# A change to a kernel

A Trainium2 kernel in raw Bass. Each change is traced through the code before it is run; then its result is given, and at the end why.

## The inputs

From the reference program:

~~~python
D_MODEL = 1024
BATCH = 1
SEQ = 512
DEPTH = 1
MIX_WIDTH = D_MODEL
CONV_WIDTH = MIX_WIDTH // 2
CONV_GROUPS = 8
CONV_K = 3
MLSTM_HEADS = 4
MLSTM_V_DIM = (MIX_WIDTH - CONV_WIDTH) // MLSTM_HEADS
MLSTM_QK_DIM = MLSTM_V_DIM // 2
CHUNK = 128
D_FF = 2816
FFN_RESIDUAL_SCALE = 0.5
EPS = 1e-6
NEG_INF = -1e30
IN_SIZES = (CONV_WIDTH, CONV_WIDTH, CONV_WIDTH,
            MLSTM_HEADS * MLSTM_QK_DIM, MLSTM_HEADS * MLSTM_QK_DIM,
            MLSTM_HEADS * MLSTM_V_DIM, MLSTM_HEADS * MLSTM_V_DIM,
            2 * MLSTM_HEADS, 2 * MLSTM_HEADS)
W_IN_COLS = sum(IN_SIZES)
N_HEADS = 16
HEAD_DIM = D_MODEL // N_HEADS
D_ATTN = N_HEADS * HEAD_DIM
BLOCK_Q = 128
SB_SCALE = HEAD_DIM ** -0.5
POOL_WINDOWS = (2, 4, 8, 16)
N_POOL_GROUPS = len(POOL_WINDOWS)
D_POOL = D_MODEL
POOL_GROUP_DIM = D_POOL // N_POOL_GROUPS
SPLITS = (D_ATTN, D_ATTN, D_ATTN, D_ATTN, D_POOL, D_POOL, D_MODEL, D_MODEL)
IN_COLS = sum(SPLITS)
_drawn_inputs = setup_inputs
def setup_inputs(seed=0):
    out = dict(first_inputs(seed))
    for name, value in second_inputs(seed + 1).items():
        if name != "x":
            out[name + "_2"] = value
    return out
def setup_inputs(seed=0):
    import zlib
    import numpy as np
    out = dict(_drawn_inputs(seed))
    spreads = {}
    factors = {'conv_b': 4.475,
     'gate_i_bias': 8.0,
     'mlstm_norm': 3.189,
     'norm_ffn2_post': 3.614,
     'norm_gain_2': 8.0,
     'b_ada_2': 8.0,
     'pool_scale_2': 8.0}
    for name, (base, spread) in spreads.items():
        noise = np.random.default_rng([zlib.crc32(name.encode()), seed]).standard_normal(out[name].shape)
        drawn = base * np.exp(spread * noise) if base else spread * noise
        out[name] = __import__('jax').numpy.asarray(drawn.astype(out[name].dtype))
    for name, factor in factors.items():
        out[name] = (out[name] * factor).astype(out[name].dtype)
    return out
~~~

## The kernel

This version passes the check below. Parts that the changes do not touch are left out, as marked.

~~~python
import concourse.bass as bass
from concourse import mybir
from contextlib import ExitStack
fp32 = mybir.dt.float32
f32r = mybir.dt.float32r
bf16 = mybir.dt.bfloat16
ALU = mybir.AluOpType
ACT = mybir.ActivationFunctionType
P = 128
T = 512
TB = T // P
D = 1024
KD = D // P
FF = 2816
KF = FF // P
SLOT = 2048
# ... lines 17 to 22 stand in the diff
CONV = 512
QO, KO, VO, OO, GO = 3 * CONV, 3 * CONV + 256, 3 * CONV + 512, 3 * CONV + 1024, 3 * CONV + 1536
# ... lines 25 to 27 left out
NFI = 2 * FF // CB
NFO = KF // 2
S_F1I = 0
S_F1O = S_F1I + NFI
S_MIX = S_F1O + NFO
S_MO = S_MIX + 12
S_F2I = S_MO + 4
S_F2O = S_F2I + NFI
S_ATT = S_F2O + NFO
S_POOL = S_ATT + 2 * PAIRS
S_FIN = S_POOL + 9
S_OUT = S_FIN + 16
S_END = S_OUT + 4
# ... lines 41 to 57 left out
        self.engine, self.sem, self.base, self.n, self.i, self.per = engine, sem, 0, 0, None, 0
# ... lines 59 to 63 left out
    def link(self, instruction):
        self.n += 1
        at = self.base + self.n
        if self.i is not None:
            at = self.i * self.per + at
        instruction.then_inc(self.sem, 1)
        self.engine.wait_ge(self.sem, at)
def program(nc, a, out):
    with ExitStack() as ctx:
        keep = ctx
        def sb(name, shape, dt=fp32, where=None):
            return (where or keep).enter_context(nc.sbuf_tensor(name, shape, dt))
        def sem(name):
            return ctx.enter_context(nc.semaphore(name))
        xT = sb("xT", [P, KD, T])
        ah = sb("ah", [P, KD, T], f32r)
        al = sb("al", [P, KD, T], f32r)
        raw = [sb(f"raw{i}", [P, SLOT]) for i in range(2)]
        wh = [sb(f"wh{i}", [P, SLOT], f32r) for i in range(2)]
# ... lines 83 to 88 stand in the diff
        maskF = sb("maskF", [P, P])
        maskB = sb("maskB", [P, P])
        identb = sb("identb", [P, P], bf16)
        maskS = sb("maskS", [P, P], bf16)
        zero1 = sb("zero1", [P, 1])
        par_rows = sb("par_rows", [P, P])
        par = sb("par", [P, P])
# ... lines 96 to 98 left out
        mod = sb("mod", [P, 24])
        gmod = sb("gmod", [P, KD])
        cT = sb("cT", [P, TB, 64])
        invc = sb("invc", [P, 4, 16])
        h7 = sb("h7", [P, T])
# ... lines 104 to 109 stand in the diff
            ada = sb("ada", [P, 3 * D], where=phase)
        with ExitStack() as phase:
            xtok = sb("xtok", [P, TB, D], where=phase)
# ... lines 113 to 118 stand in the diff
            Nm = sb("Nm", [P, 4, T], where=phase)
            mrow = sb("mrow", [64, T], where=phase)
            erow = sb("erow", [64, T], where=phase)
# ... lines 122 to 124 left out
            kS = sb("kS", [P, T], where=phase)
            cgS = sb("cgS", [P, 2, T], where=phase)
            ux = sb("ux", [P, 2, T + 2], where=phase)
# ... lines 128 to 139 stand in the diff
            gah = sb("gah", [P, KD, T], f32r, where=phase)
            gal = sb("gal", [P, KD, T], f32r, where=phase)
            with ExitStack() as inner:
# ... lines 143 to 168 left out
        ps = ctx.enter_context(nc.psum_tensor("ps", [P, 8, T], fp32))
        raw_full = [sem(f"raw_full{i}") for i in range(2)]
        hi_done, lo_done = sem("hi_done"), sem("lo_done")
# ... lines 172 to 180 stand in the diff
        h7_done = sem("h7_done")
        sc_done, ada_in, ada_step, ada_mm, mod_done = sem("sc_done"), sem("ada_in"), sem("ada_step"), sem("ada_mm"), sem("mod_done")
        act_self, dve_self, pool_self = sem("act_self"), sem("dve_self"), sem("pool_self")
        gpad, gw_hi, gw_lo, gate_mm = sem("gpad"), sem("gw_hi"), sem("gw_lo"), sem("gate_mm")
        z_done, abs_done, ln_done, rows_done, erow_done = sem("z_done"), sem("abs_done"), sem("ln_done"), sem("rows_done"), sem("erow_done")
# ... lines 186 to 189 left out
        y_done = sem("y_done")
        att_init = sem("att_init")
        q_mm, sig_done, w_done, t_mm, thi_done, tlo_done = sem("q_mm"), sem("sig_done"), sem("w_done"), sem("t_mm"), sem("thi_done"), sem("tlo_done")
        v_mm, vhi_done, vlo_done, pv_mm, ga_done, gah_done, gal_done = sem("v_mm"), sem("vhi_done"), sem("vlo_done"), sem("pv_mm"), sem("ga_done"), sem("gah_done"), sem("gal_done")
        qe_done, ke_done, ve_done, sz_done, zs_done = sem("qe_done"), sem("ke_done"), sem("ve_done"), sem("sz_done"), sem("zs_done")
# ... lines 195 to 201 stand in the diff
        col, n_par = {}, 0
        for name, rows in vectors:
            col[name] = n_par
            n_par += rows
        def pcol(name, k):
            return par[:, col[name] + k:col[name] + k + 1]
# ... lines 208 to 224 left out
        def _(sp):
# ... lines 226 to 234 left out
            def ffn(base_in, w_in, base_out, w_out):
                with sp.Fori(0, NFI // 2) as i:
                    gate, up = sp.snap(i * CB), sp.snap(i * CB + FF)
                    sp.wait_ge(lo_done, i * 2 + max(base_in - 1, 0))
                    load(base_in, w_in[:, :, bass.ds(gate, CB)])
                    sp.wait_ge(lo_done, i * 2 + base_in)
                    load(base_in + 1, w_in[:, :, bass.ds(up, CB)])
                with sp.Fori(0, NFO // 2) as i:
                    chunk = [sp.snap(i * 4), sp.snap(i * 4 + 2)]
                    for j in range(2):
                        sp.wait_ge(lo_done, i * 2 + (base_out + j - 1))
                        load(base_out + j, w_out[:, bass.ds(chunk[j], 2), :])
                sp.wait_ge(lo_done, base_out + NFO - 2)
                load(base_out + NFO - 1, w_out[:, 2 * (NFO - 1):2 * NFO, :])
# ... lines 249 to 275 left out
            with sp.Fori(1, 5) as c:
                at = [sp.snap(c * CB + (c0 - CB)) for c0 in (6 * D, 0, 7 * D, 0)]
                for j, w in enumerate((WHI, WBA, WHI, WBB)):
                    sp.wait_ge(lo_done, c * 4 + (S_FIN + j - 5))
                    load(S_FIN + j, w[:, :, bass.ds(at[j], CB)])
# ... lines 281 to 290 stand in the diff
            landed[n] = landed.get(n - 2, 0) + 16 * (2 if n in double else 1)
        @block.gpsimd
        def _(pool):
            chain = Chain(pool, pool_self)
# ... lines 295 to 314 left out
            with pool.Fori(0, 3 * KD) as j:
# ... lines 316 to 321 left out
                chain.link(nc.gpsimd.tensor_tensor(ada_raw[:, 0:2, :], ada_raw[:, 0:2, :], ada_raw[:, 2:4, :], ALU.add))
                nc.gpsimd.tensor_tensor(ada[:, bass.ds(j * P, P)], ada_raw[:, 0, :], ada_raw[:, 1, :],
                                        ALU.add).then_inc(ada_step, 1)
# ... lines 325 to 331 stand in the diff
            nc.gpsimd.memset(gl[:].bitcast(fp32), 0.0).then_inc(gpad, 1)
            pool.wait_ge(slot_used, S_ATT)
# ... lines 334 to 345 left out
        for s in MSLOTS:
# ... lines 347 to 353 stand in the diff
        def _(act):
            chain = Chain(act, act_self)
            at = 0
            for name, rows in vectors:
                act.dma_start(par_rows[at:at + rows, :], flat(a[name]).rearrange("(r p) -> r p", p=P)).then_inc(par_in, 16)
# ... lines 359 to 366 left out
            def hi(n, i=0):
                step = landed[n] - landed[n - 2] if n >= 2 else 16
                act.wait_ge(raw_full[n % 2], i * step + landed[n])
# ... lines 370 to 414 stand in the diff
                        unit(j + 2, i)
# ... lines 416 to 434 stand in the diff
                act.wait_ge(wk_mm, work[0])
                source = ps[:, 4 + (work[0] - 1) % 2, :]
                nc.scalar.activation(target, source if view is None else view(source), ACT.Copy, scale=scale).then_inc(wk_free, 1)
            n_slot = 0
            for step in MIXER:
# ... lines 440 to 493 left out
                elif kind == "hn":
# ... lines 495 to 499 left out
                    nc.scalar.activation(tt[:, h, :], tt[:, h, :], ACT.Sqrt).then_inc(hsr_done, 1)
            act.wait_ge(slot_used, S_MO)
# ... lines 502 to 514 stand in the diff
                if kind == "Q":
# ... lines 516 to 521 left out
                elif kind == "V":
                    act.wait_ge(v_mm, r + 1)
                    act.wait_ge(pv_mm, r * 2)
                    bank = ps[:, 6, :].rearrange("p (b d) -> p b d", d=P)
# ... lines 526 to 606 left out
            for j in range(4):
                act.wait_ge(mg_done, j + 1)
# ... lines 609 to 674 stand in the diff
                        unit(j + 2, i)
# ... lines 676 to 694 stand in the diff
                last = nc.vector.tensor_tensor(gl[:, :, cols], gw[:, :, HEADS * q:HEADS * q + HEADS],
# ... lines 696 to 701 stand in the diff
                if kind == "slot":
                    p, what = step[1:]
                    b = 2 * (n_slot % 2)
                    lo(S_MIX + n_slot + 2)
                    n_slot += 1
                    if what == "hc":
# ... lines 708 to 711 left out
                        for tap in (1, 0, 2):
# ... lines 713 to 718 left out
                            chain.link(last)
                    elif what == "bg":
                        dve.wait_ge(slot_used, S_MIX + n_slot)
# ... lines 722 to 728 stand in the diff
                elif kind == "rows":
                    dve.wait_ge(z_done, 1)
                    nc.vector.scalar_tensor_tensor(lrow, zrow, -1.0, zrow, ALU.mult, ALU.min).then_inc(abs_done, 1)
# ... lines 732 to 769 left out
                elif kind == "hn":
# ... lines 771 to 777 left out
                    nc.vector.tensor_tensor(yT[:, 4 + head, :], dt_[:], sgo[:, h, :], ALU.mult).then_inc(y_done, 1)
            for j in range(4):
# ... lines 780 to 792 stand in the diff
                if kind == "Q":
# ... lines 794 to 800 left out
                elif kind == "V":
                    dve.wait_ge(vhi_done, r + 1)
                    bank = ps[:, 6, :].rearrange("p (b d) -> p b d", d=P)
# ... lines 804 to 895 left out
            with dve.Fori(0, 4) as c:
                for j in range(4):
# ... lines 898 to 905 left out
                    elif j == 3:
# ... lines 907 to 910 left out
                        nc.vector.tensor_tensor(mg[:, bass.ds(c * 2, 2), :], m1[:], m2[:], ALU.add).then_inc(mg_done, 1)
            for j in range(4):
                dve.wait_ge(rhi_done, R_OUT + j + 1)
                nc.vector.tensor_tensor(al[:, 2 * j:2 * j + 2, :], mg[:, 2 * j:2 * j + 2, :], ah[:, 2 * j:2 * j + 2, :].bitcast(fp32),
# ... lines 915 to 928 stand in the diff
                nc.tensor.matmul(bank, w[0], m[0], start=start, stop=False)
                nc.tensor.matmul(bank, w[0], m[1], start=False, stop=False)
# ... lines 931 to 945 stand in the diff
                pe.wait_ge(rlo_done, ready)
                for kk in range(2):
                    for c in blocks:
                        if kk == 0 and before:
                            before(c)
                        at = slice(kk * D + c * P, kk * D + (c + 1) * P)
# ... lines 952 to 1001 stand in the diff
                if work[0] > 2:
                    pe.wait_ge(wk_free, work[0] - 2)
                return ps[:, 4 + (work[0] - 1) % 2, :]
            n_slot = 0
            for step in MIXER:
                kind = step[0]
# ... lines 1008 to 1023 stand in the diff
                    for b in range(TB):
                        last = nc.tensor.transpose(bank[:, b * 64:(b + 1) * 64], crow[:, b * P:(b + 1) * P], ident[0:64, 0:64])
# ... lines 1026 to 1046 left out
                elif kind == "mm":
# ... lines 1048 to 1052 left out
                    order = range(TB) if d == 0 else range(TB - 1, -1, -1)
# ... lines 1054 to 1058 left out
                elif kind == "hn":
                    p, h = step[1:]
                    pe.wait_ge(hsq_done, 2 * p + h + 1)
# ... lines 1062 to 1074 stand in the diff
                    i = step[2]
                    idx, n = 4 * h + i, (i + 1) * P
# ... lines 1077 to 1080 left out
                    bank, d = ps[:, 4 + idx % 2, :], slice(DK * h, DK * h + DK)
# ... lines 1082 to 1109 left out
                def steps(k):
                    for step in ATT_STEPS.get(8 * j + k, []):
                        att_step(step, r)
# ... lines 1113 to 1145 left out
            with pe.Fori(0, 4) as c:
                for j, moving in enumerate(((ah, al), (gah, gal), (ah, al), (dh, dl))):
# ... lines 1148 to 1154 left out
                    if j == 3:
# ... lines 1156 to 1171 stand in the diff
    from concourse import mybir as m
# ... lines 1173 to 1182 left out
~~~

## The check

Each version is built for the chip and then run in the instruction-level simulator with its race detector on. The run must end, and the outputs must be finite and agree with the reference within bounds. A version can fail by a data race, a semaphore race, a deadlock, NaN or inf, wrong values, a read of memory that it has not written, or a refusal by the build. The simulator fills memory that was never written with NaN and refuses most reads of bytes that still belong to an earlier tile.

## Change 1, to the kernel above

~~~diff
--- before.py
+++ after.py
@@ -17,6 +17,7 @@
 CB = SLOT // KD
 EPS = 1e-6
 NEG = -1e30
+ORDER = [7, 6, 4, 0, 1, 2, 3, 5]
 HEADS = 4
 DK = 64
 DV = 128
@@ -83,6 +84,9 @@
         wl = [sb(f"wl{i}", [P, SLOT], f32r) for i in range(2)]
         sq = sb("sq", [P, 2, T])
         rstd = sb("rstd", [P, T])
+        r4 = sb("r4", [P, TB])
+        diag = sb("diag", [P, TB, P])
+        scrap = sb("scrap", [P, 4])
         tt = sb("tt", [P, 2, T])
         ident = sb("ident", [P, P])
         ones = sb("ones", [P, P])
@@ -104,6 +108,7 @@
         with ExitStack() as phase:
             hid = sb("hid", [P, KF, T], where=phase)
             sg = sb("sg", [P, 2, T], where=phase)
+            gt = sb("gt", [P, 2, T], where=phase)
             rh = sb("rh", [P, 2, 2, T], f32r, where=phase)
             rl = sb("rl", [P, 2, 2, T], f32r, where=phase)
             ada_raw = sb("ada_raw", [P, KD, P], where=phase)
@@ -113,6 +118,9 @@
         with ExitStack() as phase:
             outS = sb("outS", [P, TB, D], where=phase)
         with ExitStack() as phase:
+            with ExitStack() as inner:
+                gh = sb("gh", [P, KD, P], f32r, where=inner)
+                gl = sb("gl", [P, KD, P], f32r, where=inner)
             E = sb("E", [P, 2, TB, T], where=phase)
             Sx = sb("Sx", [P, TB, T], where=phase)
             Mb = sb("Mb", [P, 4, T], where=phase)
@@ -128,12 +136,8 @@
             ct = sb("ct", [P, 2, T], where=phase)
             sgo = sb("sgo", [P, 2, T], where=phase)
             hs = sb("hs", [P, 2, T], where=phase)
-            dg = sb("dg", [P, TB, P], where=phase)
-            with ExitStack() as inner:
-                gh = sb("gh", [P, KD, P], f32r, where=inner)
-                gl = sb("gl", [P, KD, P], f32r, where=inner)
             yT = sb("yT", [P, KD, T], where=phase)
-        dt_ = h7
+        dt_, dg = h7, diag
         zrow, lrow = E[:, 0, 0, :], E[:, 0, 1, :]
         frow, brow, crow = E[0:64, 0, 2, :], E[0:64, 0, 3, :], E[0:64, 1, 0, :]
         with ExitStack() as phase:
@@ -172,9 +176,12 @@
         slot_used = sem("slot_used")
         x_in, par_in = sem("x_in"), sem("par_in")
         const_done, par_cols, par_ready = sem("const_done"), sem("par_cols"), sem("par_ready")
-        xt_mm, xt_free = sem("xt_mm"), sem("xt_free")
+        xt_mm = sem("xt_mm")
         x_ready = sem("x_ready")
         sq_done, sum_acc, var_done, rstd_done = sem("sq_done"), sem("sum_acc"), sem("var_done"), sem("rstd_done")
+        diag_done, rb_done = sem("diag_done"), sem("rb_done")
+        bank_done = sem("bank_done")
+        gt_done, ut_done = sem("gt_done"), sem("ut_done")
         t_done, ah_done, a_ready = sem("t_done"), sem("ah_done"), sem("a_ready")
         silu_done, hid_ready = sem("silu_done"), sem("hid_ready")
         rhi_done, rlo_done = sem("rhi_done"), sem("rlo_done")
@@ -195,7 +202,7 @@
         u_in, zsig, zb_done, d_done, dhi_done, dlo_done = sem("u_in"), sem("zsig"), sem("zb_done"), sem("d_done"), sem("dhi_done"), sem("dlo_done")
         pw_mm, yb_t, ybh_done, ybl_done = sem("pw_mm"), sem("yb_t"), sem("ybh_done"), sem("ybl_done")
         sm_done, m_done, mg_done = sem("sm_done"), sem("m_done"), sem("mg_done")
-        ot_mm, ot_done, out_done = sem("ot_mm"), sem("ot_done"), sem("out_done")
+        ot_mm, ota_done, otv_done, out_done = sem("ot_mm"), sem("ota_done"), sem("otv_done"), sem("out_done")
         vectors = [("norm_ffn1_pre", 8), ("norm_ffn1_post", 8), ("norm_mix_pre", 8), ("norm_mix_post", 8),
                    ("norm_ffn2_pre", 8), ("norm_ffn2_post", 8), ("norm_gain_2", 8), ("final_gain_2", 8),
                    ("c_2", 8), ("b_ada_2", 24), ("pool_scale_2", 8), ("conv_w", 12), ("conv_b", 4), ("mlstm_norm", 4)]
@@ -281,10 +288,13 @@
             for j in range(4):
                 sp.wait_ge(lo_done, S_OUT + j - 1)
                 load(S_OUT + j, WHO[:, 2 * j:2 * j + 2, :])
-            sp.wait_ge(ot_done, KD)
-            for b in range(TB):
-                sp.dma_start(out[0, b * P:(b + 1) * P, :], outS[:, b, :]).then_inc(out_done, 16)
-            sp.wait_ge(out_done, 16 * TB)
+            view = out.rearrange("o (b p) c -> p (o b) c", p=P)
+            half = slice(0, D // 2), slice(D // 2, D)
+            sp.wait_ge(ota_done, 3)
+            sp.wait_ge(otv_done, 5)
+            for c in half:
+                sp.dma_start(view[:, :, c], outS[:, :, c]).then_inc(out_done, 16)
+            sp.wait_ge(out_done, 16 * 2)
         double = {S_MIX + j for j, s in enumerate(MSLOTS) if s[2] == "qk"} | set(range(S_ATT, S_POOL + 2))
         landed = {}
         for n in range(S_END):
@@ -325,7 +335,6 @@
                 pool.wait_ge(ada_step, j + 1)
             chain.leave(3 * KD)
             pool.wait_ge(slot_used, S_MIX)
-            pool.wait_ge(ada_mm, 1)
             nc.gpsimd.memset(gh[:].bitcast(fp32), 0.0)
             nc.gpsimd.memset(ux[:, :, 0:1], 0.0)
             nc.gpsimd.memset(ux[:, :, T + 1:T + 2], 0.0)
@@ -347,7 +356,11 @@
             tally[s[2] in DVE_EVAC] += 1
             evacuated.append((pf_dve if s[2] in DVE_EVAC else pf_act, tally[s[2] in DVE_EVAC]))
         R_F1, R_MO, R_F2, R_OUT = 0, NFO, NFO + 4, 2 * NFO + 4
-        LAST = [7, 0, 1, 2, 3, 4, 5, 6]
+        def whole(o, last, j):
+            return (bank_done, 7 * o + j + 1) if j < 7 else (slot_used, last + 1)
+        T_OF = {1: 0, 2: 1, 3: 2, 5: 3, 6: 4, 7: 5}
+        OUT_ORDER = ORDER[1:] + ORDER[:1]
+        OUT_ACT, OUT_DVE = [1, 4, 7], [0, 2, 3, 5, 6]
         def span(direction, b):
             return (b * P, T) if direction == 0 else (0, (b + 1) * P)
         @block.scalar
@@ -370,45 +383,59 @@
                 if n >= 2:
                     act.wait_ge(slot_used, i * 2 + (n - 1))
                 nc.scalar.activation(wh[n % 2][:], raw[n % 2][:], ACT.Copy).then_inc(hi_done, 1)
-            def squares(stage, ready, order=range(KD), banks=False):
-                for j, k in enumerate(order):
+            def squares(stage, ready, banks=False):
+                for j, k in enumerate(ORDER):
                     ready(j, k)
                     if 8 * stage + j >= 2:
                         act.wait_ge(sum_acc, 8 * stage + j - 1)
                     source = xT[:, k, :] if not banks else ps[:, k, :] if k < 7 else h7[:]
                     nc.scalar.activation(sq[:, j % 2, :], source, ACT.Square).then_inc(sq_done, 1)
+            def root(stage):
                 act.wait_ge(var_done, stage + 1)
-                nc.scalar.activation(rstd[:], rstd[:], ACT.Sqrt).then_inc(rstd_done, 1)
+                nc.scalar.activation(r4[:], r4[:], ACT.Sqrt).then_inc(rstd_done, 1)
+            def load_root(n):
+                nc.scalar.activation(scrap[:, n:n + 1], zero1[:], ACT.Sqrt)
             def pre_norm(stage, pre, x_stage, shift=False):
                 squares(stage, lambda j, k: act.wait_ge(x_ready, 8 * x_stage + j + 1))
-                for k in range(KD):
-                    act.wait_ge(t_done, 8 * stage + k + 1)
+                root(stage)
+                for j, k in enumerate(ORDER):
+                    act.wait_ge(t_done, 8 * T_OF[stage] + j + 1)
                     if shift:
-                        nc.scalar.activation(ah[:, k, :], tt[:, k % 2, :], ACT.Identity, bias=mod[:, k:k + 1]).then_inc(ah_done, 1)
+                        nc.scalar.activation(ah[:, k, :], tt[:, j % 2, :], ACT.Identity, bias=mod[:, k:k + 1]).then_inc(ah_done, 1)
                     else:
-                        nc.scalar.activation(ah[:, k, :], tt[:, k % 2, :], ACT.Copy).then_inc(ah_done, 1)
-            def post_norm(stage, last):
+                        nc.scalar.activation(ah[:, k, :], tt[:, j % 2, :], ACT.Copy).then_inc(ah_done, 1)
+            def scaled_hi(pre, x_stage, gain):
+                for j, k in enumerate(ORDER):
+                    act.wait_ge(x_ready, 8 * x_stage + j + 1)
+                    nc.scalar.activation(ah[:, k, :], xT[:, k, :], ACT.Copy, scale=pcol(gain, k)).then_inc(ah_done, 1)
+            def post_norm(stage, o, last):
+                load_root(o)
                 def ready(j, k):
-                    if j == 0:
-                        act.wait_ge(slot_used, last + 1)
                     if k == 7:
-                        act.wait_ge(h7_done, (stage + 1) // 2)
+                        act.wait_ge(h7_done, o + 1)
+                    else:
+                        act.wait_ge(*whole(o, last, j))
                 squares(stage, ready, banks=True)
-            def out_hi(first, j, source, target, ready):
-                ready()
-                nc.scalar.activation(target, source, ACT.Copy).then_inc(rhi_done, 1)
-            def ffn(f, base_in, base_out):
-                with act.Fori(0, NFI // 2) as i:
-                    hi(base_in + 2, i)
-                    act.wait_ge(hid_ready, i + f * NFO)
-                    nc.scalar.activation(sg[:], ps[:, 0:2, :], ACT.Silu).then_inc(silu_done, 1)
-                    hi(base_in + 3, i)
+                root(stage)
+            def ffn(f, stage, base_in, base_out):
                 def unit(j, i=0):
                     act.wait_ge(hid_ready, i * 2 + (f * NFO + j + 1))
-                    act.wait_ge(slot_used, i * 2 + (base_out + j - 1))
+                    if j >= 2:
+                        act.wait_ge(slot_used, i * 2 + (base_out + j - 1))
                     nc.scalar.activation(rh[:, j % 2, :, :], hid[:, bass.ds(i * 4 + 2 * j, 2), :], ACT.Copy).then_inc(rhi_done, 1)
-                unit(0)
-                unit(1)
+                def pair(i, units=()):
+                    hi(base_in + 2, i)
+                    if isinstance(i, int) and i == 0:
+                        root(stage)
+                    for j in units:
+                        unit(j)
+                    act.wait_ge(gt_done, i + (f * NFO + 1))
+                    nc.scalar.activation(sg[:], gt[:], ACT.Silu).then_inc(silu_done, 1)
+                    hi(base_in + 3, i)
+                pair(0)
+                with act.Fori(1, NFO - 1) as i:
+                    pair(i)
+                pair(NFO - 1, (0, 1))
                 with act.Fori(0, 4) as i:
                     for j in range(2):
                         hi(base_out + j + 2, i)
@@ -416,19 +443,22 @@
                 hi(base_out + 10)
                 unit(10)
                 hi(base_out + 11)
-                hi(base_out + 12)
             hi(0)
+            act.wait_ge(par_ready, 1)
+            scaled_hi(0, 0, "norm_ffn1_pre")
             hi(1)
-            act.wait_ge(par_ready, 1)
+            squares(0, lambda j, k: None)
             nc.scalar.activation(sc[:], par[:, col["c_2"]:col["c_2"] + KD], ACT.Silu).then_inc(sc_done, 1)
-            pre_norm(0, 0, 0)
-            ffn(0, S_F1I, S_F1O)
-            post_norm(1, S_MIX - 1)
+            act.wait_ge(const_done, 1)
+            load_root(3)
+            ffn(0, 0, S_F1I, S_F1O)
+            post_norm(1, 0, S_MIX - 1)
             act.wait_ge(gpad, 1)
             for q in range(4):
                 instruction = nc.scalar.activation(gh[:, :, 32 * q:32 * q + HEADS], gw[:, :, HEADS * q:HEADS * q + HEADS], ACT.Copy)
             instruction.then_inc(gw_hi, 1)
             pre_norm(2, 1, 1)
+            hi(S_MIX + 1)
             work = [0]
             def from_work(target, view=None, scale=1.0):
                 work[0] += 1
@@ -502,13 +532,16 @@
             for j in range(4):
                 act.wait_ge(pf_dve if j < 2 else y_done, 2 * (j + 1) if j < 2 else 2 * (j - 1))
                 nc.scalar.activation(ah[:, 2 * j:2 * j + 2, :], yT[:, 2 * j:2 * j + 2, :], ACT.Copy).then_inc(rhi_done, 1)
-            for j in range(4):
+            for j in range(3):
                 hi(S_MO + j + 2)
-            post_norm(3, S_F2I - 1)
-            pre_norm(4, 2, 2)
-            ffn(1, S_F2I, S_F2O)
-            post_norm(5, S_ATT - 1)
+            post_norm(3, 1, S_F2I - 1)
+            scaled_hi(2, 2, "norm_ffn2_pre")
+            hi(S_F2I + 1)
+            squares(4, lambda j, k: None)
+            ffn(1, 4, S_F2I, S_F2O)
+            post_norm(5, 2, S_ATT - 1)
             pre_norm(6, 3, 3, shift=True)
+            hi(S_ATT + 1)
             act.wait_ge(att_init, 1)
             def att_step(step, r):
                 kind, h = step[0], step[1] if len(step) > 1 else 0
@@ -609,66 +642,102 @@
                 nc.scalar.activation(ah[:, 2 * j:2 * j + 2, :], mg[:, 2 * j:2 * j + 2, :], ACT.Copy).then_inc(rhi_done, 1)
             for j in range(2):
                 hi(S_OUT + j + 2)
-            squares(7, lambda j, k: act.wait_ge(x_ready, 8 * 4 + j + 1), order=LAST)
-            for k in range(KD):
-                act.wait_ge(ot_mm, k + 1)
-                nc.scalar.activation(outS[:, :, k * P:(k + 1) * P], ps[:, 4 + k % 2, :].rearrange("p (b d) -> p b d", d=P),
-                                     ACT.Copy).then_inc(ot_done, 1)
+            load_root(3)
+            squares(7, lambda j, k: act.wait_ge(x_ready, 8 * 4 + j + 1))
+            root(7)
+            for n in OUT_ACT:
+                act.wait_ge(ot_mm, n + 1)
+                k = OUT_ORDER[n]
+                for b in range(TB):
+                    last = nc.scalar.activation(outS[:, b, k * P:(k + 1) * P], ps[:, k, b * P:(b + 1) * P], ACT.Copy, scale=r4[:, b:b + 1])
+                last.then_inc(ota_done, 1)
         @block.vector
         def _(dve):
             chain = Chain(dve, dve_self)
             def lo(n, i=0):
                 dve.wait_ge(hi_done, i * 2 + (n + 1))
                 nc.vector.tensor_tensor(wl[n % 2][:], raw[n % 2][:], wh[n % 2][:].bitcast(fp32), ALU.subtract).then_inc(lo_done, 1)
-            def variance(stage):
+            def variance(stage, bank, spread=True):
                 dve.wait_ge(sum_acc, 8 * stage + 8)
-                chain.link(nc.vector.tensor_scalar(rstd[:], ps[:, 7, :], 1.0 / D, EPS, ALU.mult, ALU.add))
-                nc.vector.reciprocal(rstd[:], rstd[:]).then_inc(var_done, 1)
+                chain.link(nc.vector.tensor_scalar(r4[:], ps[:, bank, 0:TB], 1.0 / D, EPS, ALU.mult, ALU.add))
+                nc.vector.reciprocal(r4[:], r4[:]).then_inc(var_done, 1)
                 dve.wait_ge(rstd_done, stage + 1)
+                if spread:
+                    nc.vector.tensor_tensor(diag[:], ident[:].unsqueeze(1).to_broadcast([P, TB, P]),
+                                            r4[:].unsqueeze(2).to_broadcast([P, TB, P]), ALU.mult).then_inc(diag_done, 1)
+                    dve.wait_ge(rb_done, stage + 1)
             def pre_norm(stage, pre, gain, shift=False):
-                variance(stage)
-                def scaled(k):
-                    if k >= 2:
-                        dve.wait_ge(a_ready, 8 * pre + k - 1)
-                    nc.vector.scalar_tensor_tensor(tt[:, k % 2, :], xT[:, k, :], gain(k), rstd[:], ALU.mult, ALU.mult).then_inc(t_done, 1)
+                variance(stage, 4)
+                def scaled(j):
+                    if j >= 2:
+                        dve.wait_ge(a_ready, 8 * pre + j - 1)
+                    k = ORDER[j]
+                    nc.vector.scalar_tensor_tensor(tt[:, j % 2, :], xT[:, k, :], gain(k), ps[:, 4, :], ALU.mult, ALU.mult).then_inc(t_done, 1)
                 scaled(0)
-                for k in range(KD):
-                    if k + 1 < KD:
-                        scaled(k + 1)
-                    dve.wait_ge(ah_done, 8 * pre + k + 1)
+                for j, k in enumerate(ORDER):
+                    if j + 1 < KD:
+                        scaled(j + 1)
+                    dve.wait_ge(ah_done, 8 * pre + j + 1)
                     if shift:
-                        nc.vector.scalar_tensor_tensor(al[:, k, :], tt[:, k % 2, :], mod[:, k:k + 1], ah[:, k, :].bitcast(fp32),
+                        nc.vector.scalar_tensor_tensor(al[:, k, :], tt[:, j % 2, :], mod[:, k:k + 1], ah[:, k, :].bitcast(fp32),
                                                        ALU.add, ALU.subtract).then_inc(a_ready, 1)
                     else:
-                        nc.vector.tensor_tensor(al[:, k, :], tt[:, k % 2, :], ah[:, k, :].bitcast(fp32), ALU.subtract).then_inc(a_ready, 1)
-            def post_norm(stage, last, gain, factor, x_stage):
-                dve.wait_ge(slot_used, last + 1)
+                        nc.vector.tensor_tensor(al[:, k, :], tt[:, j % 2, :], ah[:, k, :].bitcast(fp32), ALU.subtract).then_inc(a_ready, 1)
+            def scaled_lo(j, pre, gain):
+                k = ORDER[j]
+                dve.wait_ge(ah_done, 8 * pre + j + 1)
+                nc.vector.scalar_tensor_tensor(al[:, k, :], xT[:, k, :], pcol(gain, k), ah[:, k, :].bitcast(fp32),
+                                               ALU.mult, ALU.subtract).then_inc(a_ready, 1)
+            def post_norm(stage, o, last, gain, factor, x_stage, after=None):
+                dve.wait_ge(*whole(o, last, 0))
                 nc.vector.tensor_copy(h7[:], ps[:, 7, :]).then_inc(h7_done, 1)
-                variance(stage)
-                def scaled(k):
-                    if k >= 2:
-                        dve.wait_ge(x_ready, 8 * x_stage + k - 1)
-                    nc.vector.scalar_tensor_tensor(tt[:, k % 2, :], ps[:, k, :] if k < 7 else h7[:], pcol(gain, k), rstd[:],
+                variance(stage, 7)
+                chain.link(nc.vector.tensor_copy(rstd[:], ps[:, 7, :]))
+                def scaled(j):
+                    if j >= 2:
+                        dve.wait_ge(x_ready, 8 * x_stage + j - 1)
+                    k = ORDER[j]
+                    dve.wait_ge(*whole(o, last, j))
+                    nc.vector.scalar_tensor_tensor(tt[:, j % 2, :], ps[:, k, :] if k < 7 else h7[:], pcol(gain, k), rstd[:],
                                                    ALU.mult, ALU.mult).then_inc(t_done, 1)
                 scaled(0)
-                for k in range(KD):
-                    if k + 1 < KD:
-                        scaled(k + 1)
-                    dve.wait_ge(t_done, 8 * stage + k + 1)
-                    nc.vector.scalar_tensor_tensor(xT[:, k, :], tt[:, k % 2, :], factor, xT[:, k, :], ALU.mult, ALU.add).then_inc(x_ready, 1)
-            def ffn(f, base_in, base_out):
-                with dve.Fori(0, NFI // 2) as i:
-                    lo(base_in + 2, i)
-                    lo(base_in + 3, i)
-                    dve.wait_ge(silu_done, i + (f * NFO + 1))
-                    dve.wait_ge(slot_used, i * 2 + (base_in + 2))
-                    nc.vector.tensor_tensor(hid[:, bass.ds(i * 2, 2), :], sg[:], ps[:, 2:4, :], ALU.mult).then_inc(hid_ready, 1)
+                for j, k in enumerate(ORDER):
+                    if j + 1 < KD:
+                        scaled(j + 1)
+                    dve.wait_ge(t_done, 8 * T_OF[stage] + j + 1)
+                    nc.vector.scalar_tensor_tensor(xT[:, k, :], tt[:, j % 2, :], factor, xT[:, k, :], ALU.mult, ALU.add).then_inc(x_ready, 1)
+                    if after and j:
+                        after(j - 1)
+                if after:
+                    after(KD - 1)
+            def ffn(f, stage, base_in, base_out):
+                r2 = rstd[:].unsqueeze(1).to_broadcast([P, 2, T])
                 def unit(j, i=0):
                     dve.wait_ge(rhi_done, i * 2 + ((R_F1, R_F2)[f] + j + 1))
                     nc.vector.tensor_tensor(rl[:, j % 2, :, :], hid[:, bass.ds(i * 4 + 2 * j, 2), :],
                                             rh[:, j % 2, :, :].bitcast(fp32), ALU.subtract).then_inc(rlo_done, 1)
-                unit(0)
-                unit(1)
+                def pair(i, units=()):
+                    lo(base_in + 2, i)
+                    if isinstance(i, int) and i == 0:
+                        variance(stage, 4)
+                        chain.link(nc.vector.tensor_copy(rstd[:], ps[:, 4, :]))
+                    else:
+                        dve.wait_ge(hid_ready, i + f * NFO)
+                    dve.wait_ge(slot_used, i * 2 + (base_in + 1))
+                    gate = ps[:, 6:8, :] if isinstance(i, int) and i == 0 else ps[:, 0:2, :]
+                    nc.vector.tensor_tensor(gt[:], gate, r2, ALU.mult).then_inc(gt_done, 1)
+                    for j in units:
+                        unit(j)
+                    dve.wait_ge(silu_done, i + (f * NFO + 1))
+                    dve.wait_ge(slot_used, i * 2 + (base_in + 2))
+                    nc.vector.tensor_tensor(gt[:], sg[:], ps[:, 2:4, :], ALU.mult).then_inc(ut_done, 1)
+                    dve.wait_ge(ut_done, i + (f * NFO + 1))
+                    nc.vector.tensor_tensor(hid[:, bass.ds(i * 2, 2), :], gt[:], r2, ALU.mult).then_inc(hid_ready, 1)
+                    lo(base_in + 3, i)
+                pair(0)
+                with dve.Fori(1, NFO - 1) as i:
+                    pair(i)
+                pair(NFO - 1, (0, 1))
                 with dve.Fori(0, 4) as i:
                     for j in range(2):
                         lo(base_out + j + 2, i)
@@ -676,19 +745,19 @@
                 lo(base_out + 10)
                 unit(10)
                 lo(base_out + 11)
-                lo(base_out + 12)
             nc.vector.memset(gbias[:], 0.0).then_inc(par_cols, 1)
-            dve.wait_ge(xt_mm, 1)
+            for j, k in enumerate(ORDER):
+                dve.wait_ge(xt_mm, j + 1)
+                nc.vector.tensor_copy(xT[:, k, :], ps[:, j % 4, :]).then_inc(x_ready, 1)
+            dve.wait_ge(xt_mm, KD + 1)
             nc.vector.tensor_copy(par[:, 0:n_par], ps[:, 7, 0:n_par]).then_inc(par_ready, 1)
-            for k in range(KD):
-                dve.wait_ge(xt_mm, k + 2)
-                nc.vector.tensor_copy(xT[:, k, :], ps[:, k % 4, :]).then_inc(x_ready, 1)
             lo(0)
+            dve.wait_ge(par_ready, 1)
+            for j in range(KD):
+                scaled_lo(j, 0, "norm_ffn1_pre")
             lo(1)
-            dve.wait_ge(par_ready, 1)
-            pre_norm(0, 0, lambda k: pcol("norm_ffn1_pre", k))
-            ffn(0, S_F1I, S_F1O)
-            post_norm(1, S_MIX - 1, "norm_ffn1_post", 0.5, 1)
+            ffn(0, 0, S_F1I, S_F1O)
+            post_norm(1, 0, S_MIX - 1, "norm_ffn1_post", 0.5, 1)
             dve.wait_ge(gw_hi, 1)
             for q in range(4):
                 cols = slice(32 * q, 32 * q + HEADS)
@@ -696,6 +765,7 @@
                                                gh[:, :, cols].bitcast(fp32), ALU.subtract)
             last.then_inc(gw_lo, 1)
             pre_norm(2, 1, lambda k: pcol("norm_mix_pre", k))
+            lo(S_MIX + 1)
             n_slot = 0
             for step in MIXER:
                 kind = step[0]
@@ -722,7 +792,7 @@
                         nc.vector.tensor_tensor(yT[:, 2 * p:2 * p + 2, :], ct[:], ps[:, b:b + 2, :], ALU.mult).then_inc(pf_dve, 1)
                 elif kind == "gates":
                     dve.wait_ge(ada_mm, 1)
-                    nc.vector.tensor_tensor(mod[:], ps[:, 0, 0:24], par[:, col["b_ada_2"]:col["b_ada_2"] + 24], ALU.add).then_inc(mod_done, 1)
+                    nc.vector.tensor_tensor(mod[:], ps[:, 7, 0:24], par[:, col["b_ada_2"]:col["b_ada_2"] + 24], ALU.add).then_inc(mod_done, 1)
                     dve.wait_ge(mod_done, 1)
                     chain.link(nc.vector.tensor_scalar(gmod[:], mod[:, 8:16], 1.0, None, ALU.add))
                     chain.link(nc.vector.tensor_tensor(gmod[:], gmod[:], par[:, col["norm_gain_2"]:col["norm_gain_2"] + 8], ALU.mult))
@@ -780,13 +850,14 @@
                 dve.wait_ge(rhi_done, R_MO + j + 1)
                 nc.vector.tensor_tensor(al[:, 2 * j:2 * j + 2, :], yT[:, 2 * j:2 * j + 2, :], ah[:, 2 * j:2 * j + 2, :].bitcast(fp32),
                                         ALU.subtract).then_inc(rlo_done, 1)
-            for j in range(4):
+            for j in range(3):
                 lo(S_MO + j + 2)
-            post_norm(3, S_F2I - 1, "norm_mix_post", 1.0, 2)
-            pre_norm(4, 2, lambda k: pcol("norm_ffn2_pre", k))
-            ffn(1, S_F2I, S_F2O)
-            post_norm(5, S_ATT - 1, "norm_ffn2_post", 0.5, 3)
+            post_norm(3, 1, S_F2I - 1, "norm_mix_post", 1.0, 2, after=lambda j: scaled_lo(j, 2, "norm_ffn2_pre"))
+            lo(S_F2I + 1)
+            ffn(1, 4, S_F2I, S_F2O)
+            post_norm(5, 2, S_ATT - 1, "norm_ffn2_post", 0.5, 3)
             pre_norm(6, 3, lambda k: gmod[:, k:k + 1], shift=True)
+            lo(S_ATT + 1)
             dve.wait_ge(att_init, 1)
             def att_step(step, r):
                 kind, h = step[0], step[1] if len(step) > 1 else 0
@@ -915,14 +986,25 @@
                                         ALU.subtract).then_inc(rlo_done, 1)
             for j in range(2):
                 lo(S_OUT + j + 2)
-            dve.wait_ge(slot_used, S_END)
-            for k in LAST:
+            def gained(j):
+                k = ORDER[j]
+                dve.wait_ge(x_ready, 8 * 4 + j + 1)
+                if j >= 3:
+                    dve.wait_ge(ot_mm, j - 2)
+                target = h7[:] if k == 7 else tt[:, j % 2, :]
+                nc.vector.tensor_scalar(target, xT[:, k, :], pcol("final_gain_2", k), None, ALU.mult).then_inc(t_done, 1)
+            for j, k in enumerate(ORDER):
+                dve.wait_ge(*whole(3, S_END - 1, j))
                 nc.vector.scalar_tensor_tensor(xT[:, k, :], ps[:, k, :], mod[:, 16 + k:17 + k], xT[:, k, :], ALU.mult, ALU.add).then_inc(x_ready, 1)
-            variance(7)
-            for k in range(KD):
-                if k >= 2:
-                    dve.wait_ge(ot_mm, k - 1)
-                nc.vector.scalar_tensor_tensor(tt[:, k % 2, :], xT[:, k, :], pcol("final_gain_2", k), rstd[:], ALU.mult, ALU.mult).then_inc(t_done, 1)
+                if j:
+                    gained(j - 1)
+            gained(KD - 1)
+            variance(7, 7, spread=False)
+            for n in OUT_DVE:
+                dve.wait_ge(ot_mm, n + 1)
+                k = OUT_ORDER[n]
+                nc.vector.tensor_tensor(outS[:, :, k * P:(k + 1) * P], ps[:, k, :].rearrange("p (b d) -> p b d", d=P),
+                                        r4[:].unsqueeze(2).to_broadcast([P, TB, P]), ALU.mult).then_inc(otv_done, 1)
         @block.tensor
         def _(pe):
             def three(bank, w, m, start, stop):
@@ -931,15 +1013,15 @@
                 return nc.tensor.matmul(bank, w[1], m[0], start=False, stop=stop)
             def in_slot(n, i, banks, moving, steps=None, ready=None, each=2):
                 pe.wait_ge(lo_done, i * each + (n + 1))
-                for k in range(KD):
+                for j, k in enumerate(ORDER):
                     if steps:
-                        steps(k)
+                        steps(j)
                     if ready is not None:
-                        pe.wait_ge(a_ready, 8 * ready + k + 1)
+                        pe.wait_ge(a_ready, 8 * ready + j + 1)
                     for c in range(2):
                         at = slice(k * CB + c * P, k * CB + (c + 1) * P)
                         last = three(ps[:, banks + c, :], (wh[n % 2][:, at], wl[n % 2][:, at]),
-                                     (moving[0][:, k, :], moving[1][:, k, :]), k == 0, k == KD - 1)
+                                     (moving[0][:, k, :], moving[1][:, k, :]), j == 0, j == KD - 1)
                 last.then_inc(slot_used, 1)
             def out_slot(n, i, moving, ready, first=False, last=False, blocks=range(KD), before=None):
                 pe.wait_ge(lo_done, i * 2 + (n + 1))
@@ -952,50 +1034,83 @@
                         end = three(ps[:, c, :], (wh[n % 2][:, at], wl[n % 2][:, at]), (moving[0][:, kk, :], moving[1][:, kk, :]),
                                     first and kk == 0, last and kk == 1)
                 end.then_inc(slot_used, 1)
-            def sums(stage, before=None):
+            def last_slot(n, moving, ready, o, stage, before=None, whole_bank=None):
+                pe.wait_ge(lo_done, n + 1)
+                pe.wait_ge(rlo_done, ready)
+                for j, c in enumerate(ORDER):
+                    for kk in range(2):
+                        at = slice(kk * D + c * P, kk * D + (c + 1) * P)
+                        end = three(ps[:, c, :], (wh[n % 2][:, at], wl[n % 2][:, at]), (moving[0][:, kk, :], moving[1][:, kk, :]),
+                                    False, kk == 1)
+                    end.then_inc(bank_done if j < 7 else slot_used, 1)
+                    if j >= 2:
+                        if j == 2:
+                            before()
+                        sum_of(stage, 7, j - 2)
+                        if whole_bank:
+                            whole_bank(j - 2)
+                for j in (6, 7):
+                    sum_of(stage, 7, j)
+                    if whole_bank:
+                        whole_bank(j)
+            def sum_of(stage, bank, j):
+                pe.wait_ge(sq_done, 8 * stage + j + 1)
+                for b in range(TB):
+                    last = nc.tensor.matmul(ps[:, bank, b:b + 1], sq[:, j % 2, b * P:(b + 1) * P], ones[:, 0:1],
+                                            start=j == 0 and b == 0, stop=j == KD - 1 and b == TB - 1)
+                last.then_inc(sum_acc, 1)
+            def sums(stage, bank):
                 for j in range(KD):
-                    pe.wait_ge(sq_done, 8 * stage + j + 1)
-                    if j == 0 and before:
-                        before()
-                    nc.tensor.matmul(ps[:, 7, :], ones[:], sq[:, j % 2, :], start=j == 0, stop=j == KD - 1).then_inc(sum_acc, 1)
-            def ffn(f, pre, base_in, base_out):
-                with pe.Fori(0, NFI // 2) as i:
-                    pe.wait_ge(silu_done, i + f * NFO)
-                    in_slot(base_in, i, 0, (ah, al), ready=pre)
-                    pe.wait_ge(hid_ready, i + f * NFO)
-                    in_slot(base_in + 1, i, 2, (ah, al))
+                    sum_of(stage, bank, j)
+            def spread(stage, bank):
+                pe.wait_ge(diag_done, stage + 1)
+                nc.tensor.matmul(ps[:, bank, :], ones[:], diag[:].rearrange("p b t -> p (b t)"), start=True, stop=True).then_inc(rb_done, 1)
+            def ffn(f, pre, stage, base_in, base_out, o):
+                def pair(i):
+                    first = isinstance(i, int) and i == 0
+                    if not first:
+                        pe.wait_ge(gt_done, i + f * NFO)
+                        in_slot(base_in, i, 0, (ah, al))
+                    else:
+                        if f:
+                            pe.wait_ge(t_done, 8 * T_OF[3] + 2)
+                        in_slot(base_in, 0, 6, (ah, al), ready=pre)
+                        sums(stage, 4)
+                    if f or not first:
+                        pe.wait_ge(ut_done, i + f * NFO)
+                    in_slot(base_in + 1, i, 2, (ah, al), steps=(lambda j: spread(stage, 4) if j == 3 else None) if first else None)
+                pair(0)
+                with pe.Fori(1, NFO) as i:
+                    pair(i)
                 def unit(j, i=0, **more):
                     out_slot(base_out + j, i, (rh[:, j % 2, :, :], rl[:, j % 2, :, :]), i * 2 + ((R_F1, R_F2)[f] + j + 1), **more)
                 def free(c):
                     if c == 0:
-                        pe.wait_ge(silu_done, (f + 1) * NFO)
+                        pe.wait_ge(gt_done, (f + 1) * NFO)
                     if c == 2:
-                        pe.wait_ge(hid_ready, (f + 1) * NFO)
+                        pe.wait_ge(ut_done, (f + 1) * NFO)
                 unit(0, first=True, blocks=[4, 5, 6, 7, 0, 1, 2, 3], before=free)
                 with pe.Fori(0, 4) as i:
                     unit(1, i)
                     unit(2, i)
                 unit(9)
-                unit(10, last=True)
+                last_slot(base_out + 10, (rh[:, 0, :, :], rl[:, 0, :, :]), (R_F1, R_F2)[f] + 11, o, stage + 1,
+                          lambda: pe.wait_ge(h7_done, o + 1))
+                spread(stage + 1, 7)
             pe.wait_ge(const_done, 1)
+            pe.wait_ge(x_in, 16 * TB)
+            for j, k in enumerate(ORDER):
+                if j >= 4:
+                    pe.wait_ge(x_ready, j - 3)
+                for b in range(TB):
+                    last = nc.tensor.transpose(ps[:, j % 4, b * P:(b + 1) * P], xtok[:, b, k * P:(k + 1) * P], ident[:])
+                last.then_inc(xt_mm, 1)
             pe.wait_ge(par_in, 16 * (len(vectors) + 5))
             nc.tensor.transpose(ps[:, 7, 0:n_par], par_rows[0:n_par, :], ident[0:n_par, 0:n_par]).then_inc(xt_mm, 1)
-            pe.wait_ge(x_in, 16 * TB)
-            for k in range(KD):
-                if k >= 4:
-                    pe.wait_ge(x_ready, k - 3)
-                for b in range(TB):
-                    last = nc.tensor.transpose(ps[:, k % 4, b * P:(b + 1) * P], xtok[:, b, k * P:(k + 1) * P], ident[:])
-                last.then_inc(xt_mm, 1)
-            sums(0, lambda: pe.wait_ge(par_ready, 1))
-            ffn(0, 0, S_F1I, S_F1O)
-            sums(1, lambda: pe.wait_ge(h7_done, 1))
-            pe.wait_ge(ada_step, 3 * KD)
-            pe.wait_ge(t_done, 8 * 1 + 1)
-            for j in range(3 * KD):
-                last = nc.tensor.matmul(ps[:, 0, j:j + 1], ada[:, j * P:(j + 1) * P], ones[:, 0:1], start=True, stop=True)
-            last.then_inc(ada_mm, 1)
-            sums(2)
+            ffn(0, 0, 0, S_F1I, S_F1O, 0)
+            pe.wait_ge(t_done, 8 * T_OF[1] + 3)
+            sums(2, 4)
+            spread(2, 4)
             work = [0]
             def use_work():
                 work[0] += 1
@@ -1008,16 +1123,18 @@
                 if kind == "slot":
                     if n_slot >= 2:
                         pe.wait_ge(*evacuated[n_slot - 2])
-                    elif n_slot == 0:
-                        pe.wait_ge(mod_done, 1)
                     in_slot(S_MIX + n_slot, 0, 2 * (n_slot % 2), (ah, al))
                     n_slot += 1
                 elif kind == "gates":
                     pe.wait_ge(gw_lo, 1)
-                    for k in range(KD):
-                        pe.wait_ge(a_ready, 8 * 1 + k + 1)
-                        last = three(ps[:, 6, :], (gh[:, k, :], gl[:, k, :]), (ah[:, k, :], al[:, k, :]), k == 0, k == KD - 1)
+                    for j, k in enumerate(ORDER):
+                        pe.wait_ge(a_ready, 8 * 1 + j + 1)
+                        last = three(ps[:, 6, :], (gh[:, k, :], gl[:, k, :]), (ah[:, k, :], al[:, k, :]), j == 0, j == KD - 1)
                     last.then_inc(gate_mm, 1)
+                    pe.wait_ge(ada_step, 3 * KD)
+                    for j in range(3 * KD):
+                        last = nc.tensor.matmul(ps[:, 7, j:j + 1], ada[:, j * P:(j + 1) * P], ones[:, 0:1], start=True, stop=True)
+                    last.then_inc(ada_mm, 1)
                 elif kind == "cols":
                     pe.wait_ge(rows_done, 1)
                     bank = use_work()
@@ -1062,13 +1179,14 @@
                     nc.tensor.matmul(use_work(), ones[:], sq[:, h, :], start=True, stop=True).then_inc(wk_mm, 1)
             pe.wait_ge(pf_dve, 4)
             pe.wait_ge(y_done, 4)
-            for j in range(4):
-                out_slot(S_MO + j, 0, (ah[:, 2 * j:2 * j + 2, :], al[:, 2 * j:2 * j + 2, :]), R_MO + j + 1, first=j == 0, last=j == 3)
-            sums(3, lambda: pe.wait_ge(h7_done, 2))
-            sums(4)
-            ffn(1, 2, S_F2I, S_F2O)
-            sums(5, lambda: pe.wait_ge(h7_done, 3))
-            sums(6)
+            for j in range(3):
+                out_slot(S_MO + j, 0, (ah[:, 2 * j:2 * j + 2, :], al[:, 2 * j:2 * j + 2, :]), R_MO + j + 1, first=j == 0)
+            last_slot(S_F2I - 1, (ah[:, 6:8, :], al[:, 6:8, :]), R_MO + 4, 1, 3, lambda: pe.wait_ge(h7_done, 2))
+            spread(3, 7)
+            ffn(1, 2, 4, S_F2I, S_F2O, 2)
+            pe.wait_ge(t_done, 8 * T_OF[5] + 3)
+            sums(6, 4)
+            spread(6, 4)
             def att_step(step, r):
                 kind, h = step[0], step[1] if len(step) > 1 else 0
                 if kind == "Q":
@@ -1156,16 +1274,18 @@
                         pe.wait_ge(ybl_done, 4)
                     in_slot(S_FIN + j, c, 2 * (j % 2), moving, each=4)
             pe.wait_ge(m_done, 8)
-            for j in range(4):
-                out_slot(S_OUT + j, 0, (ah[:, 2 * j:2 * j + 2, :], al[:, 2 * j:2 * j + 2, :]), R_OUT + j + 1, first=j == 0, last=j == 3)
-            sums(7)
-            for k in range(KD):
-                pe.wait_ge(t_done, 8 * 7 + k + 1)
-                if k >= 2:
-                    pe.wait_ge(ot_done, k - 1)
+            for j in range(3):
+                out_slot(S_OUT + j, 0, (ah[:, 2 * j:2 * j + 2, :], al[:, 2 * j:2 * j + 2, :]), R_OUT + j + 1, first=j == 0)
+            def turn(j):
+                k = ORDER[j]
+                pe.wait_ge(t_done, 8 * T_OF[7] + j + 1)
                 for b in range(TB):
-                    last = nc.tensor.transpose(ps[:, 4 + k % 2, b * P:(b + 1) * P], tt[:, k % 2, b * P:(b + 1) * P], ident[:])
+                    source = h7[:, b * P:(b + 1) * P] if k == 7 else tt[:, j % 2, b * P:(b + 1) * P]
+                    last = nc.tensor.transpose(ps[:, k, b * P:(b + 1) * P], source, ident[:])
                 last.then_inc(ot_mm, 1)
+            last_slot(S_END - 1, (ah[:, 6:8, :], al[:, 6:8, :]), R_OUT + 4, 3, 7, lambda: None, lambda j: turn(j) if j else None)
+            pe.wait_ge(var_done, 8)
+            turn(0)
 def kernel(**inputs):
     import numpy as np
     import concourse.bacc as bacc
~~~

### Trace

1. The diff, in order.
- `ORDER`: one block order `[7,6,4,0,1,2,3,5]`.
- New SBUF: `r4` [P,4], `diag` [P,4,P], `scrap` [P,4], `gt` [P,2,T] in the first phase. `gh`/`gl` move to the start of the mixer phase, under `E`; `dg` becomes `diag`.
- New semaphores: `diag_done`, `rb_done`, `bank_done`, `gt_done`, `ut_done`, `ota_done`, `otv_done`.
- SP: two output DMAs. Pool: the `ada_mm` wait goes.
- ACT: `root` on `r4`, `load_root`, `scaled_hi`, a new ffn, and a final copy with `scale=r4`.
- DVE: token-wise variance, `diag`, `gt`, `scaled_lo`, `gained`, and a final multiply by `r4`.
- PE: `last_slot`, `sum_of` (banks 4 and 7), `spread`, ada matmuls in bank 7, `turn`.

2. Start. PE transposes into bank `j % 4`. At j=4 it waits `x_ready` 1, so copy 0 is out of bank 0; at j=7 it waits 4. The parameter transpose makes `xt_mm` 9, and DVE waits `KD + 1` = 9. ACT's `scaled_hi` waits `par_ready` and `x_ready` j+1, and `scaled_lo` waits `ah_done` j+1. Closed.

3. `sum_of`: is a partial sum cleared by the start flags? Only j=0, b=0 has `start`. By the Trainium skill's PSUM page this clears the bank's bits, so columns 1..3 overwrite at j=0 and add later. Token p of block b lands in `r4[p,b]`. `spread` multiplies ones by `ident*r4` and gives r4 of each token along the free axis. Shapes are 128x1 and 128x512. Closed.

4. Ffn pair 0, f=0. PE fills banks 6,7 and `slot_used` becomes 1; `sums(0,4)` follows. ACT has finished `scaled_hi` and `hi(1)` before `squares`, so sums and squares alternate. `hi(2)` needs `slot_used` 1, then `root(0)` needs `var_done` 1, which DVE gives after `lo(2)`. DVE waits `rb_done` 1, met by `spread` at j=3 of slot 1, which needs `diag_done` 1. No cycle. The gate is read from banks 6:8, matching the PE write.

5. Pairs 1, 5 and 10. PE waits `gt_done` i before banks 0,1 and `ut_done` i before banks 2,3. DVE overwrites `gt` after `silu_done` i+1, so ACT's read is over, and reads it back after its own `ut_done` i+1. At pair 10, ACT's `hi(22)` precedes units 0 and 1, which need `hid_ready` 1 and 2; DVE's units come before its `silu_done` wait, so both sides meet. Unit 0's block 4 start is behind the old `rstd` copy, and `free` guards banks 0 and 2. Closed.

6. `last_slot`: could a sum overwrite bank 7 unread? `before()` waits `h7_done` o+1. The thresholds `7*o+j+1` match seven increments per use, and j=7 uses `slot_used`. ACT's square j=2 needs `sum_acc` 1, issued after bank j=2. After `spread(1,7)` DVE copies `rstd` through `chain.link`. Closed.

7. Bank 4 before `sums(2,4)`: `t_done >= 3` means j=2, bank 4, is read. For f=1, `t_done >= 18` covers j=0 (h7) and j=1 (bank 6), and the later `a_ready` waits cover the other banks. Counts: `T_OF` gives six groups of eight, stages 0 and 4 producing none. `x_ready` groups 0..4 agree.

8. `gh`/`gl` cover the first 8 KiB of the phase, formerly `hid`. Pool waits `slot_used` S_MIX, behind every `hid` read. `zrow` in `E` overlaps `gh`; its writer is in left-out lines, but z comes from the gate matmul in bank 6, which has consumed `gh`. `ada` now begins at 44+4+4+8+8+4 = 72 KiB. `ux` ends near 54 KiB plus three left-out tensors, so a clash would need over 18 KiB of them; the printed lines do not show one.

9. Removed `mod_done` wait at slot 0: could slot 0 read `ah` too early? In the passing code slot 0 waited on DVE's "gates", while DVE's slot step waits through `lo` on slot 0 itself, so "gates" must precede the first slot in `MIXER`. PE's "gates" waits all eight `a_ready`. Closed.

10. Second norm chain: `scaled_hi(2,2)` waits `x_ready` 16+j+1, and DVE's `after(j-1)` waits `ah_done` 16+j. The preceding `variance(3)` needs `sum_acc` 32, so PE is finished with `ah`/`al`. `hi(S_F2I+1)` keeps slot order. Closed.

11. Tail, PE and DVE. `gained(3)` rewrites `tt[1]` after `ot_mm` 1, which is turn(1). Turn j waits `t_done` 40+j+1, and bank k was read before that. Turn(0) waits `var_done` 8 before reusing bank 7. SP waits `ota_done` 3 and `otv_done` 5, matching lists of three and five. No deadlock.

12. Tail, `r4`. DVE reads it after `dve.wait_ge(rstd_done, stage + 1)` = 8. ACT runs `root(7)`: `activation(r4[:], r4[:], ACT.Sqrt).then_inc(rstd_done, 1)`. Its next instruction, n=1, waits only `act.wait_ge(ot_mm, n + 1)` = 2, then uses `scale=r4[:, b:b+1]`. Does that wait carry the Sqrt's completion? `ot_mm` 2 is turn(2), which depends on `t_done` 43 and no `rstd_done`. At n=4, `ot_mm` 5 is turn(5), likewise. At n=7, `ot_mm` 8 follows `var_done` 8, which precedes the Sqrt. No ACT wait on `rstd_done` exists here.

13. Does ACT's queue order suffice? The Trainium skill's VectorE page says issue order does not make a same-engine read-after-write safe, and names a ScalarE output used as the next op's `scale` being read stale. The kernel follows that: DVE links its `r4` steps and waits on its own `ut_done`, and ACT owns a `Chain` on `act_self`. In earlier stages ACT never reads `r4` back after its Sqrt, so this dependency is new.

14. Other legality: the final DVE multiply has one PSUM input and one SBUF broadcast. `ACT.Copy` with a per-partition scale fits the ScalarE page, which admits pointer scale operands; a builder objection cannot be excluded. Repeat writes to `scrap[:, 3]` lie far apart across many waits.

15. Ranking: the unordered Sqrt-to-scale read of `r4` on ACT holds on every schedule, since no semaphore path joins the two. No earlier stop was found. The forecast is a data race at the output scaling, with a small remainder for a detector that accepts ACT's queue order.

Verdict before the run: it fails with a data race (chance of passing: 17 in 100).

### Result

The version failed with a data race.

~~~text
RaceCondition: Single-core race (core 0)
READ(r4) without proper synchronization with prior op WRITE(r4) which is Activation instruction #695, but this READ is only synchronized with Activation instructions through #694.
Prior Instruction I-1516 : ACT Activation wait:S[var_done]>=8 out=[dt.float32@r4_set:[[4, 128], [1, 4]]] in=[dt.float32@r4_set:[[4, 128], [1, 4]], 0, 1, 0] func=ActivationFunctionType.Sqrt  update:S[rstd_done]++1
Current Instruction I-1518 : ACT Activation wait:S[ot_mm]>=2 out=[dt.float32@outS_set+512:[[4096, 128], [1, 128]]] in=[dt.float32@ps_set+2048:[[4096, 128], [1, 128]], 0, dt.float32@r4_set:[[4, 128], [1, 1]], 0] func=ActivationFunctionType.Copy 
~~~

## Trying a fix

Steps 12, 13 and 15 found this fault. Instruction I-1516 is the Sqrt of root(7), Activation #695. I-1518 waits for ot_mm at 2 and reads r4 as its scale, ordered only through #694. The repair must make ACT await rstd_done 8 before the OUT_ACT loop.

~~~diff
--- before.py
+++ after.py
@@ -646,4 +646,5 @@
             squares(7, lambda j, k: act.wait_ge(x_ready, 8 * 4 + j + 1))
             root(7)
+            act.wait_ge(rstd_done, 8)
             for n in OUT_ACT:
                 act.wait_ge(ot_mm, n + 1)
~~~

Stages 0 to 7 each call root once, so rstd_done reaches 8 exactly when the last Sqrt has completed, and every scaled copy follows that wait. The Sqrt needs only var_done 8, which needs the sums and no output copy, so no cycle forms. The remaining risk is a fault hidden behind this one: the outS writes now shared by ACT and DVE, the reuse of bank 7, or wrong values. The printed counts for these agree. Chance of passing: 86 in 100.

The patched version passed the check.

The pass confirms that the added wait removes the race and that none of the later faults that the forecast feared shows; the patched version was not run on a chip. The patch cures the fault by naming the increment that the first scaled copy needs. It orders only the scaled copies after the Sqrt whose output they read, and keeps the whole change.

## Why change 1 failed

The deciding rule is that issue order on ACT or DVE does not order a read after a write. The check enforces it, and the Trainium skill's VectorE page states it for the chip, where a copy here could scale by the value that `r4` held before the Sqrt. This plain-output form was not run on a chip.

In the kernel before the change DVE read `rstd` behind `rstd_done`, and ACT's final copies took no per-token scale.

The trace in hindsight. Steps 12 and 13 decided it.

Step 6, "`before()` waits `h7_done` o+1", fails for o=3, which passes `lambda: None`; bank 7 is protected there by `sq_done`, behind the `x_ready` of DVE's bank-7 read. In the same step "`sum_acc` 1" should be `8 * stage + 1`, so 9 at stage 1. Both conclusions stand.

Step 13, "a ScalarE output", is too wide: the page measured an accumulator output.

Step 8 left three tensors unseen and step 9 inferred the order of `MIXER`. The pass of the patched version, which differs from the failing one by one wait, settles for the simulator the doubts of step 8 and the builder doubt of step 14.

To carry over. When a change makes ACT or DVE read what it wrote itself, as a `scale` operand or any other, check that an explicit drain stands between the two or that a wait before the read can be met only after the writing instruction has completed. That instruction's own increment serves, and so does one that is ordered after it; a wait on the producer of another operand need not cover it.
